# A change to a kernel

A Trainium2 kernel in Tile. Each change is traced through the code before it is run; then its result is given, and at the end why.

## The inputs

From the reference program:

~~~python
D_MODEL = 1024
BATCH = 1
SEQ = 256
DEPTH = 2
CHUNK = 64
Q_BLOCK = 128
HEAD_DIM = 64
N_HEADS_TOTAL = D_MODEL // HEAD_DIM
N_HEADS_B = N_HEADS_TOTAL // 4
N_HEADS_A = (N_HEADS_TOTAL - N_HEADS_B) // 2
N_HEADS_C = N_HEADS_TOTAL - N_HEADS_A - N_HEADS_B
DIFF_QK_DIM = HEAD_DIM // 2
DIFF_V_DIM = HEAD_DIM
WIDTH_A = N_HEADS_A * HEAD_DIM
WIDTH_B = N_HEADS_B * DIFF_V_DIM
WIDTH_C = N_HEADS_C * HEAD_DIM
B_QK_WIDTH = N_HEADS_B * 2 * DIFF_QK_DIM
D_MIX = WIDTH_A + WIDTH_B + WIDTH_C
IN_COLS = 3 * WIDTH_A + 2 * B_QK_WIDTH + WIDTH_B + 3 * WIDTH_C
LEFT_CHUNKS = 8
BAND = (LEFT_CHUNKS + 1) * CHUNK
REL_CLIP = 128
D_FF = 2816
NORM_EPS = 1e-6
NEG_INF = -1e30
FFN_RESIDUAL_WEIGHT = 0.5
kernel_name = "hybrid_chunk_causal_hymba_encoder"
_drawn_inputs = setup_inputs
def setup_inputs(seed: int = 0) -> dict:
    key = jax.random.key(seed)
    ks = jax.random.split(key, 32)
    f32 = jnp.float32
    def nrm(k, shape, scale):
        return jax.random.normal(k, shape, f32) * scale
    def gain(k, shape):
        return 1.0 + 0.05 * jax.random.normal(k, shape, f32)
    L = DEPTH
    return {
        "x": jax.random.normal(ks[0], (BATCH, SEQ, D_MODEL), f32),
        "ffn1_pre_g": gain(ks[1], (L, D_MODEL)),
        "ffn1_w_gate": nrm(ks[2], (L, D_MODEL, D_FF), D_MODEL ** -0.5),
        "ffn1_w_up": nrm(ks[3], (L, D_MODEL, D_FF), D_MODEL ** -0.5),
        "ffn1_w_down": nrm(ks[4], (L, D_FF, D_MODEL), D_FF ** -0.5),
        "ffn1_post_g": gain(ks[5], (L, D_MODEL)),
        "mix_pre_g": gain(ks[6], (L, D_MODEL)),
        "w_in": nrm(ks[7], (L, D_MODEL, IN_COLS), D_MODEL ** -0.5),
        "rel_bias": nrm(ks[8], (L, N_HEADS_A, 2 * REL_CLIP + 1), 0.2),
        "diff_lambda_q1": nrm(ks[9], (L, DIFF_QK_DIM), 0.1),
        "diff_lambda_k1": nrm(ks[10], (L, DIFF_QK_DIM), 0.1),
        "diff_lambda_q2": nrm(ks[11], (L, DIFF_QK_DIM), 0.1),
        "diff_lambda_k2": nrm(ks[12], (L, DIFF_QK_DIM), 0.1),
        "diff_subln_g": gain(ks[13], (L, DIFF_V_DIM)),
        "w_out": nrm(ks[14], (L, D_MIX, D_MODEL), D_MIX ** -0.5),
        "mix_post_g": gain(ks[15], (L, D_MODEL)),
        "ffn2_pre_g": gain(ks[16], (L, D_MODEL)),
        "ffn2_w_gate": nrm(ks[17], (L, D_MODEL, D_FF), D_MODEL ** -0.5),
        "ffn2_w_up": nrm(ks[18], (L, D_MODEL, D_FF), D_MODEL ** -0.5),
        "ffn2_w_down": nrm(ks[19], (L, D_FF, D_MODEL), D_FF ** -0.5),
        "ffn2_post_g": gain(ks[20], (L, D_MODEL)),
    }
def setup_inputs(seed=0):
    import zlib
    import numpy as np
    out = dict(_drawn_inputs(seed))
    spreads = {}
    factors = {'diff_lambda_q1': 3.978, 'diff_lambda_k1': 8.0}
    for name, (base, spread) in spreads.items():
        noise = np.random.default_rng([zlib.crc32(name.encode()), seed]).standard_normal(out[name].shape)
        drawn = base * np.exp(spread * noise) if base else spread * noise
        out[name] = __import__('jax').numpy.asarray(drawn.astype(out[name].dtype))
    for name, factor in factors.items():
        out[name] = (out[name] * factor).astype(out[name].dtype)
    return out
~~~

## The kernel

This version passes the check below.

~~~python
import math
from contextlib import ExitStack
import concourse.bass as bass
import concourse.tile as tile
from concourse import mybir
from concourse._compat import with_exitstack
from concourse.masks import make_identity
F32 = mybir.dt.float32
F32R = mybir.dt.float32r
BF16 = mybir.dt.bfloat16
AF = mybir.ActivationFunctionType
ALU = mybir.AluOpType
AX = mybir.AxisListType
P = 128
SEQ = 256
D = 1024
KT = D // P
DFF = 2816
KF = DFF // P
DEPTH = 2
CLIP = 128
NH_A, NH_B, NH_C = 6, 4, 6
QA, KA, VA = 0, 384, 768
QB, KB, VB = 1152, 1408, 1664
QC, KC, VC = 1920, 2304, 2688
YA, YB, YC = 0, 384, 640
EPS = 1e-6
NEG = -1e30
BIG = 1e30
CH = 1152
NRAW = 4
NSPLIT = 9
TA = 4
class Stream:
    def __init__(self, nc, raw_pool, split_pool):
        self.nc, self.raw_pool, self.split_pool = nc, raw_pool, split_pool
        self.src, self.raw, self.parts = [], {}, {}
        self.loaded = self.cut = self.used = self.piece = 0
    def add(self, ap, kt, n):
        self.src.append((ap, kt, n))
    def load(self):
        i = self.loaded
        if i >= len(self.src):
            return
        ap, kt, n = self.src[i]
        raw = self.raw_pool.tile([P, CH], F32, tag="raw", name=f"raw{i}")
        self.nc.sync.dma_start(raw[:, : kt * n].rearrange("p (k n) -> p k n", n=n), ap)
        self.raw[i] = raw
        self.loaded += 1
    def ahead(self, pieces):
        for _ in range(pieces):
            i = self.cut
            if i >= len(self.src) or i >= self.used + NSPLIT:
                return
            _, kt, n = self.src[i]
            m = kt * n
            if self.piece == 0:
                self.hi = self.split_pool.tile([P, CH], F32R, tag="whi", name=f"whi{i}")
                self.lo = self.split_pool.tile([P, CH], F32R, tag="wlo", name=f"wlo{i}")
            a, b = ((0, m // 2), (m // 2, m))[self.piece]
            raw = self.raw[i]
            self.nc.scalar.copy(self.hi[:, a:b], raw[:, a:b])
            self.nc.vector.tensor_sub(self.lo[:, a:b], raw[:, a:b], self.hi.bitcast(F32)[:, a:b])
            self.piece += 1
            if self.piece == 2:
                self.parts[i] = (
                    self.hi[:, :m].rearrange("p (k n) -> p k n", n=n),
                    self.lo[:, :m].rearrange("p (k n) -> p k n", n=n),
                )
                self.raw.pop(i)
                self.cut, self.piece = i + 1, 0
                self.load()
    def get(self, i):
        return self.parts[i]
    def done(self, n=1):
        for _ in range(n):
            self.parts.pop(self.used)
            self.used += 1
@with_exitstack
def trunk_kernel(
    ctx: ExitStack,
    tc: tile.TileContext,
    x, f1_pre, f1_gate, f1_up, f1_down, f1_post,
    m_pre, w_in, rel_map, lq1, lk1, lq2, lk2, sub_g, w_out, m_post,
    f2_pre, f2_gate, f2_up, f2_down, f2_post,
    out,
):
    nc = tc.nc
    ctx.enter_context(tc.manual_schedule())
    const = ctx.enter_context(tc.tile_pool(name="const", bufs=1))
    raw_pool = ctx.enter_context(tc.tile_pool(name="raw_pool", bufs=NRAW))
    split_pool = ctx.enter_context(tc.tile_pool(name="split_pool", bufs=NSPLIT))
    act = ctx.enter_context(tc.tile_pool(name="act", bufs=1))
    work = ctx.enter_context(tc.tile_pool(name="work", bufs=2))
    small = ctx.enter_context(tc.tile_pool(name="small", bufs=4))
    psum = ctx.enter_context(tc.tile_pool(name="psum", bufs=4, space=bass.MemoryType.PSUM))
    xs = const.tile([P, 2, D], F32, name="xs")
    x_t = x.rearrange("b (t p) d -> (b p) t d", p=P)
    nc.sync.dma_start(xs[:, 0, :512], x_t[:, 0, :512])
    nc.scalar.dma_start(xs[:, 0, 512:], x_t[:, 0, 512:])
    def row_bcast(ap2d, row, n):
        return ap2d[row : row + 1, :n].broadcast_to([P, n])
    norms = []
    for l in range(DEPTH):
        norms += [(f1_pre, f1_post, l), (m_pre, m_post, l), (f2_pre, f2_post, l)]
    pre_tiles, post_tiles = {}, {}
    def load_pre(i):
        if i < len(norms):
            pre_tiles[i] = work.tile([P, D], F32, tag="gpre", name=f"gpre{i}", bufs=1)
            nc.gpsimd.dma_start(pre_tiles[i], row_bcast(norms[i][0], norms[i][2], D))
    def load_post(i):
        if i < len(norms):
            post_tiles[i] = work.tile([P, D], F32, tag="gpost", name=f"gpost{i}", bufs=1)
            nc.gpsimd.dma_start(post_tiles[i], row_bcast(norms[i][1], norms[i][2], D))
    pre_tiles[0] = work.tile([P, D], F32, tag="gpre", name="gpre0", bufs=1)
    nc.scalar.dma_start(pre_tiles[0], row_bcast(f1_pre, 0, D))
    nc.sync.dma_start(xs[:, 1, :], x_t[:, 1, :])
    ident = const.tile([P, P], F32, name="ident")
    make_identity(nc, ident)
    mhalf = const.tile([P, 4], F32, name="mhalf")
    nc.gpsimd.memset(mhalf, -0.5)
    stream = Stream(nc, raw_pool, split_pool)
    def rows(ap, l, k0, k1, c0, c1):
        return ap[l, k0 * P : k1 * P, c0:c1].rearrange("(k p) n -> p k n", p=P)
    def plan_ffn(gate, up, down, l):
        g = {}
        for key, ap, c0 in (("g", gate, 0), ("u", up, 0), ("g", gate, 1), ("u", up, 1)):
            for h in range(2):
                stream.add(rows(ap, l, 4 * h, 4 * h + 4, c0 * 256, c0 * 256 + 256), 4, 256)
        for f in range(4, KF, 2):
            for ap in (gate, up):
                for j in range(2):
                    c = (f + j) * P
                    stream.add(rows(ap, l, 0, KT, c, c + P), KT, P)
        for k in range(KF):
            stream.add(rows(down, l, k, k + 1, 0, D), 1, D)
    V_CUTS = ((0, 3), (3, 6), (6, 8))
    QK_TILES = (
        [c for j in range(3) for c in (QC + j * P, KC + j * P)]
        + [c for j in range(2) for c in (QB + j * P, KB + j * P)]
        + [c for j in range(3) for c in (QA + j * P, KA + j * P)]
    )
    OUT_ORDER = [5, 6, 7, 3, 4, 0, 1, 2]
    def plan_mix(l):
        for c in (VC, VA):
            for k0, k1 in V_CUTS:
                stream.add(rows(w_in, l, k0, k1, c, c + 384), k1 - k0, 384)
        for h in range(2):
            stream.add(rows(w_in, l, 4 * h, 4 * h + 4, VB, VB + 256), 4, 256)
        for c in QK_TILES:
            stream.add(rows(w_in, l, 0, KT, c, c + P), KT, P)
        for k in OUT_ORDER:
            stream.add(rows(w_out, l, k, k + 1, 0, D), 1, D)
    for l in range(DEPTH):
        plan_ffn(f1_gate, f1_up, f1_down, l)
        plan_mix(l)
        plan_ffn(f2_gate, f2_up, f2_down, l)
    for _ in range(NRAW):
        stream.load()
    negmask = const.tile([P, P], F32, name="negmask")
    tri = const.tile([P, P], F32, name="tri")
    ones = const.tile([P, P], F32, name="ones")
    nc.gpsimd.memset(ones, 1.0)
    nc.gpsimd.memset(negmask, 0.0)
    nc.gpsimd.affine_select(out=negmask, in_=negmask, compare_op=ALU.is_gt, fill=NEG, base=0,
                            pattern=[[1, P]], channel_multiplier=-1)
    nc.gpsimd.affine_select(out=tri, in_=ones, compare_op=ALU.is_ge, fill=0.0, base=0,
                            pattern=[[-1, P]], channel_multiplier=1)
    def rstd_of(v, width, name):
        r = small.tile([P, 4], F32, tag="r", name=f"r_{name}")
        nc.gpsimd.tensor_tensor(r[:, :width], v, mhalf[:, :width], ALU.pow)
        return r
    def halves_mean(ss, name):
        v = small.tile([P, 1], F32, tag="v", name=f"v_{name}")
        nc.vector.tensor_scalar(v, ss[:, 0:1], ss[:, 1:2], EPS, ALU.add, ALU.add)
        return v
    HALVES = (slice(0, 512), slice(512, 1024))
    ROOT = 1.0 / 32.0
    def mean_square(src, ss, h, nm):
        junk = work.tile([P, 512], BF16, tag="junk", name=f"junk_{nm}_{h}", bufs=1)
        nc.scalar.activation(junk, src, AF.Square, scale=ROOT, accum_out=ss[:, h : h + 1])
    def split_copy(hi, lo, src):
        nc.scalar.copy(hi, src)
        nc.vector.tensor_sub(lo, src, hi.bitcast(F32))
    class Norm:
        def __init__(self, i, t):
            self.i, self.t, self.nm = i, t, f"{i}_{t}"
        def post(self, banks, weight, slack=lambda k: None, last=None):
            i, t, nm = self.i - 1, self.t, "post" + self.nm
            ss = small.tile([P, 4], F32, tag="ss", name=f"ss_{nm}")
            fg = work.tile([P, D], F32, tag="fg", name=f"fg_{nm}", bufs=1)
            for h in range(2):
                mean_square(banks[h], ss, h, nm)
                nc.vector.scalar_tensor_tensor(fg[:, HALVES[h]], banks[h], weight, post_tiles[i][:, HALVES[h]],
                                               ALU.mult, ALU.mult)
            r = rstd_of(halves_mean(ss, nm), 1, nm)
            slack(0)
            if last is None:
                self.begin_pre()
            for h in range(2):
                nc.vector.scalar_tensor_tensor(xs[:, t, HALVES[h]], fg[:, HALVES[h]], r[:, 0:1],
                                               xs[:, t, HALVES[h]], ALU.mult, ALU.add)
                if last is None:
                    self.half_pre(h)
                else:
                    last(t, h)
            if last is None:
                self.end_pre()
                slack(1)
        def begin_pre(self):
            self.ss = small.tile([P, 4], F32, tag="ss", name=f"sp_{self.nm}")
            self.xg = work.tile([P, D], F32, tag="xg", name=f"xg_{self.nm}", bufs=1)
        def half_pre(self, h):
            t, sl = self.t, HALVES[h]
            mean_square(xs[:, t, sl], self.ss, h, "pre" + self.nm)
            eng = nc.gpsimd if h == 0 else nc.vector
            eng.tensor_mul(self.xg[:, sl], xs[:, t, sl], pre_tiles[self.i][:, sl])
        def end_pre(self):
            self.r = rstd_of(halves_mean(self.ss, "pre" + self.nm), 1, "pre" + self.nm)
        def turn(self, xT):
            xTh, xTl = xT
            t, xg = self.t, self.xg
            nc.vector.tensor_scalar(xg[:, :512], xg[:, :512], self.r[:, 0:1], None, ALU.mult)
            nc.scalar.activation(xg[:, 512:], xg[:, 512:], AF.Copy, scale=self.r[:, 0:1])
            for h in range(2):
                pt = psum.tile([P, 4, P], F32, tag="rot", name=f"pt_{self.nm}_{h}")
                for k in range(4):
                    c = h * 512 + k * P
                    nc.tensor.transpose(pt[:, k, :], xg[:, c : c + P], ident)
                split_copy(xTh[:, 4 * h : 4 * h + 4, t * P : t * P + P],
                           xTl[:, 4 * h : 4 * h + 4, t * P : t * P + P], pt)
    def mm3(ps, ah, al, bh, bl, first, last):
        nc.tensor.matmul(ps, lhsT=ah, rhs=bh, start=first, stop=False)
        nc.tensor.matmul(ps, lhsT=ah, rhs=bl, start=False, stop=False)
        nc.tensor.matmul(ps, lhsT=al, rhs=bh, start=False, stop=last)
    def tokens_out(ps, xTh, xTl, chunks, t):
        k, total = 0, sum(stream.src[c][1] for c in chunks)
        ts = slice(t * P, t * P + P)
        for c in chunks:
            wh, wl = stream.get(c)
            for j in range(stream.src[c][1]):
                mm3(ps, xTh[:, k, ts], xTl[:, k, ts], wh[:, j, :], wl[:, j, :], k == 0, k == total - 1)
                k += 1
    def cols_out(ps, xTh, xTl, c):
        wh, wl = stream.get(c)
        for k in range(KT):
            mm3(ps, wh[:, k, :], wl[:, k, :], xTh[:, k, :], xTl[:, k, :], k == 0, k == KT - 1)
    def down(i, aTh, aTl, order, tail, weight, early):
        n, c0 = len(order), stream.used
        banks = [[psum.tile([P, 512], F32, tag="acc", name=f"acc{i}_{t}_{h}") for h in range(2)] for t in range(2)]
        def one(j, t):
            wh, wl = stream.get(c0 + j)
            k = order[j]
            ts = slice(t * P, t * P + P)
            for h in range(2):
                mm3(banks[t][h], aTh[:, k, ts], aTl[:, k, ts], wh[:, 0, HALVES[h]], wl[:, 0, HALVES[h]],
                    j == 0, j == n - 1)
        for j in range(n - tail):
            one(j, 0)
            one(j, 1)
            stream.done()
            early(j, 0)
            stream.ahead(6)
        for j in range(n - tail, n):
            one(j, 0)
            early(j, 0)
        if i + 1 == 3 * DEPTH:
            def store(t, h):
                nc.sync.dma_start(out_t[:, t, HALVES[h]], xs[:, t, HALVES[h]])
            for t in range(2):
                Norm(i + 1, t).post(banks[t], weight, last=store)
                if t == 0:
                    for j in range(n - tail, n):
                        one(j, 1)
                        stream.done()
            return None
        n0, n1 = Norm(i + 1, 0), Norm(i + 1, 1)
        n0.post(banks[0], weight)
        for j in range(n - tail, n - 1):
            one(j, 1)
            stream.done()
        xT = new_xT(i + 1)
        n0.turn(xT)
        one(n - 1, 1)
        stream.done()
        stream.ahead(4)
        n1.post(banks[1], weight, slack=lambda k: stream.ahead(2))
        load_post(i + 1)
        return xT, lambda: n1.turn(xT)
    def new_xT(i):
        return (
            act.tile([P, KT, SEQ], F32R, tag="xTh", name=f"xTh{i}"),
            act.tile([P, KT, SEQ], F32R, tag="xTl", name=f"xTl{i}"),
        )
    def ffn(i, xT, turn1):
        xTh, xTl = xT
        c = stream.used
        hTh = act.tile([P, KF, SEQ], F32R, tag="bigh", name=f"hTh{i}")
        hTl = act.tile([P, KF, SEQ], F32R, tag="bigl", name=f"hTl{i}")
        pairs = [[c, c + 1], [c + 2, c + 3], [c + 4, c + 5], [c + 6, c + 7]]
        def gate(p, t):
            pg = psum.tile([P, 256], F32, tag="rot", name=f"pg{i}_{p}_{t}")
            tokens_out(pg, xTh, xTl, pairs[2 * p], t)
            sg = work.tile([P, 512], F32, tag="ta", bufs=TA, name=f"sgt{i}_{p}_{t}")
            nc.scalar.activation(sg[:, :256], pg, AF.Silu)
            return sg
        def up(sg, p, t):
            pu = psum.tile([P, 256], F32, tag="rot", name=f"pu{i}_{p}_{t}")
            tokens_out(pu, xTh, xTl, pairs[2 * p + 1], t)
            h = work.tile([P, 512], F32, tag="tb", bufs=TA, name=f"ht{i}_{p}_{t}")
            nc.vector.tensor_mul(h[:, :256], sg[:, :256], pu)
            return h
        def token_close(h, p, t):
            pt = psum.tile([P, 2, P], F32, tag="rot", name=f"pth{i}_{p}_{t}")
            for j in range(2):
                nc.tensor.transpose(pt[:, j, :], h[:, j * P : j * P + P], ident)
            split_copy(hTh[:, 2 * p : 2 * p + 2, t * P : t * P + P],
                       hTl[:, 2 * p : 2 * p + 2, t * P : t * P + P], pt)
        sg00 = gate(0, 0)
        stream.ahead(1)
        h00 = up(sg00, 0, 0)
        sg10 = gate(1, 0)
        turn1()
        token_close(h00, 0, 0)
        stream.ahead(2)
        sg01 = gate(0, 1)
        stream.done(2)
        stream.ahead(4)
        h01 = up(sg01, 0, 1)
        stream.done(2)
        stream.ahead(4)
        sg11 = gate(1, 1)
        stream.done(2)
        stream.ahead(4)
        token_close(h01, 0, 1)
        h10 = up(sg10, 1, 0)
        h11 = up(sg11, 1, 1)
        stream.done(2)
        stream.ahead(4)
        token_close(h10, 1, 0)
        load_pre(i + 1)
        closing = [(h11, 1, 1)]
        for f in range(4, KF, 2):
            cc = stream.used
            pg = psum.tile([P, 2, SEQ], F32, tag="rot", name=f"pg{i}_{f}")
            for j in range(2):
                cols_out(pg[:, j, :], xTh, xTl, cc + j)
            while closing:
                token_close(*closing.pop())
            sg = work.tile([P, 512], F32, tag="ta", bufs=TA, name=f"sg{i}_{f}")
            nc.scalar.activation(sg, pg.rearrange("p a b -> p (a b)"), AF.Silu)
            stream.done(2)
            stream.ahead(6)
            pu = psum.tile([P, 2, SEQ], F32, tag="rot", name=f"pu{i}_{f}")
            for j in range(2):
                cols_out(pu[:, j, :], xTh, xTl, cc + 2 + j)
            h = work.tile([P, 512], F32, tag="tb", bufs=TA, name=f"h{i}_{f}")
            nc.vector.tensor_mul(h, sg, pu.rearrange("p a b -> p (a b)"))
            hv = h.rearrange("p (a b) -> p a b", a=2)
            split_copy(hTh[:, f : f + 2, :], hTl[:, f : f + 2, :], hv)
            stream.done(2)
            stream.ahead(6)
        return down(i, hTh, hTl, list(range(KF)), 6, 0.5, lambda j, k: None)
    def mix(i, l, xT, turn1):
        xTh, xTl = xT
        lam_init = 0.8 - 0.6 * math.exp(-0.3 * l)
        big = act.tile([P, KF, SEQ], F32, tag="bigh", name=f"big{l}")
        qkT = big[:, :16, :]
        vyb = act.tile([P, 4 * D + NH_A * SEQ], F32, tag="bigl", name=f"vyb{l}")
        v = vyb[:, : 2 * D].rearrange("p (t d) -> p t d", t=2)
        y = vyb[:, 2 * D : 4 * D].rearrange("p (t d) -> p t d", t=2)
        c = stream.used
        vgroups = [(YC, [c, c + 1, c + 2], 384, "acc"), (YA, [c + 3, c + 4, c + 5], 384, "acc"),
                   (YB, [c + 6, c + 7], 256, "rot")]
        def values(g, t):
            y0, chunks, n, tag = vgroups[g]
            pv = psum.tile([P, 512], F32, tag=tag, name=f"pv{l}_{g}_{t}")
            tokens_out(pv[:, :n], xTh, xTl, chunks, t)
            (nc.scalar.copy if g != 1 else nc.vector.tensor_copy)(v[:, t, y0 : y0 + n], pv[:, :n])
        values(0, 0)
        stream.ahead(2)
        values(1, 0)
        turn1()
        stream.ahead(2)
        nc.scalar.preload_act_table_set("natural_log_exp_and_others")
        values(0, 1)
        stream.done(3)
        stream.ahead(6)
        values(1, 1)
        stream.done(3)
        stream.ahead(6)
        values(2, 0)
        values(2, 1)
        stream.done(2)
        stream.ahead(6)
        alibi, dist, dneg = big[:, 16 : 16 + NH_B, :], big[:, 20, :], big[:, 21, :]
        nc.gpsimd.iota(dist, pattern=[[-1, SEQ]], base=P, channel_multiplier=1,
                       allow_small_or_imprecise_dtypes=True)
        nc.vector.scalar_tensor_tensor(dneg, dist, -1.0, dist, ALU.mult, ALU.min)
        for h in range(NH_B):
            slope = 2.0 ** (-8.0 * (h + 1) / NH_B)
            nc.gpsimd.tensor_scalar(out=alibi[:, h, :], in0=dneg, scalar1=slope, scalar2=None, op0=ALU.mult)
        nc.gpsimd.memset(alibi[0:64, :, 192:256], NEG)
        biasA = vyb[:, 4 * D :].rearrange("p (h s) -> p h s", h=NH_A)
        nc.gpsimd.dma_start(biasA, rel_map[l])
        nc.gpsimd.memset(biasA[0:64, :, 192:256], NEG)
        lt = work.tile([P, 512], F32, tag="tc", bufs=2, name=f"lt{l}")
        lv = lt[:, :128].rearrange("p (a b) -> p a b", b=32)
        for j, ap in enumerate((lq1, lk1, lq2, lk2)):
            nc.gpsimd.dma_start(lv[:, j, :], row_bcast(ap, l, 32))
        gsub = small.tile([P, 64], F32, tag="gsub", name=f"gsub{l}", bufs=1)
        nc.gpsimd.dma_start(gsub, row_bcast(sub_g, l, 64))
        lp = lt[:, 128:192].rearrange("p (a b) -> p a b", b=32)
        ls = small.tile([P, 4], F32, tag="ls", name=f"ls{l}", bufs=1)
        for m in range(2):
            nc.vector.tensor_mul(lp[:, m, :], lv[:, 2 * m, :], lv[:, 2 * m + 1, :])
        nc.vector.tensor_reduce(ls[:, 0:2], lp, AX.X, ALU.add)
        nc.scalar.activation(ls[:, 2:4], ls[:, 0:2], AF.Exp)
        nlam = small.tile([P, 1], F32, tag="nlam", name=f"nlam{l}", bufs=1)
        nc.vector.tensor_sub(nlam, ls[:, 3:4], ls[:, 2:3])
        nc.vector.tensor_scalar(nlam, nlam, -lam_init, None, ALU.add)
        nc.vector.tensor_scalar(gsub, gsub, 1.0 - lam_init, None, ALU.mult)
        load_pre(i + 1)
        def project(f):
            pp = psum.tile([P, SEQ], F32, tag="rot", name=f"pp{l}_{f}")
            cols_out(pp, xTh, xTl, stream.used)
            if f % 2 == 0:
                nc.scalar.activation(qkT[:, f, :], pp, AF.Copy, scale=(32 ** -0.5 if 6 <= f < 10 else 0.125))
            else:
                nc.scalar.copy(qkT[:, f, :], pp)
        def head_c(h):
            nm = f"c{l}_{h}"
            fq, fk, b = 2 * (h // 2), 2 * (h // 2) + 1, 64 * (h % 2)
            q, k = qkT[b : b + 64, fq, :], qkT[b : b + 64, fk, :]
            s = psum.tile([P, 384], F32, tag="acc", name=f"s_{nm}")
            nc.tensor.matmul(s[:, 0:256], lhsT=k[:, 0:P], rhs=q, start=True, stop=True)
            nc.tensor.matmul(s[:, 256:384], lhsT=k[:, P:SEQ], rhs=q[:, P:SEQ], start=True, stop=True)
            z = work.tile([P, 512], F32, tag="ta", bufs=TA, name=f"z_{nm}")[:, :384]
            zv = z.rearrange("p (a b) -> p a b", b=P)
            sv = s.rearrange("p (a b) -> p a b", b=P)
            nc.vector.tensor_add(zv[:, 0:3:2, :], sv[:, 0:3:2, :], negmask.unsqueeze(1).broadcast_to([P, 2, P]))
            nc.vector.tensor_copy(zv[:, 1, :], sv[:, 1, :])
            e = work.tile([P, 512], F32, tag="tb", bufs=TA, name=f"e_{nm}")[:, :384]
            nc.scalar.activation(e, z, AF.Abs)
            nc.scalar.activation(e, e, AF.Exp, scale=-1.0)
            nc.scalar.activation(e, e, AF.Ln, bias=1.0)
            sp = work.tile([P, 512], F32, tag="tc", bufs=2, name=f"sp_{nm}")[:, :384]
            nc.vector.scalar_tensor_tensor(sp, z, 0.0, e, ALU.max, ALU.add)
            yield
            u = psum.tile([P, 384], F32, tag="acc", name=f"u_{nm}")
            nc.tensor.matmul(u[:, 0:P], lhsT=tri, rhs=sp[:, 0:P], start=True, stop=True)
            nc.tensor.matmul(u[:, P:256], lhsT=tri, rhs=sp[:, P:256], start=True, stop=False)
            nc.tensor.matmul(u[:, P:256], lhsT=ones, rhs=sp[:, 256:384], start=False, stop=True)
            nc.tensor.matmul(u[:, 256:384], lhsT=tri, rhs=sp[:, 256:384], start=True, stop=True)
            nc.vector.tensor_sub(z, z, u)
            nc.scalar.activation(e, z, AF.Exp)
            yield
            o = psum.tile([P, 2, 64], F32, tag="acc", name=f"o_{nm}")
            vs = slice(YC + 64 * h, YC + 64 * h + 64)
            nc.tensor.matmul(o[:, 0, :], lhsT=e[:, 0:P], rhs=v[:, 0, vs], start=True, stop=True)
            nc.tensor.matmul(o[:, 1, :], lhsT=e[:, P:256], rhs=v[:, 0, vs], start=True, stop=False)
            nc.tensor.matmul(o[:, 1, :], lhsT=e[:, 256:384], rhs=v[:, 1, vs], start=False, stop=True)
            nc.scalar.copy(y[:, :, vs], o)
            yield
        def soft(nm, s, bias, tag):
            p = work.tile([P, 512], F32, tag=tag, bufs=TA, name=f"p_{nm}")[:, :384]
            st = small.tile([P, 4], F32, tag="st" + tag, name=f"st_{nm}")
            for t, (a, b) in enumerate(((0, P), (P, 384))):
                nc.vector.tensor_add(p[:, a:b], s[:, a:b], bias[:, SEQ - (b - a) : SEQ])
                nc.vector.tensor_reduce(st[:, t : t + 1], p[:, a:b], AX.X, ALU.max, negate=True)
                nc.scalar.activation(p[:, a:b], p[:, a:b], AF.Exp, bias=st[:, t : t + 1],
                                     accum_out=st[:, 2 + t : 3 + t])
            return p, st
        def weighted(nm, p, vs, tag):
            pT = psum.tile([P, 3, P], F32, tag=tag, name=f"pT_{nm}")
            for j in range(3):
                nc.tensor.transpose(pT[:, j, :], p[:, j * P : j * P + P], ident)
            w = work.tile([P, 4, P], F32, tag="tc", bufs=2, name=f"wT_{nm}")[:, :3, :]
            nc.scalar.copy(w, pT)
            yield
            o = psum.tile([P, 2, 64], F32, tag=tag, name=f"o_{nm}")
            nc.tensor.matmul(o[:, 0, :], lhsT=w[:, 0, :], rhs=v[:, 0, vs], start=True, stop=True)
            nc.tensor.matmul(o[:, 1, :], lhsT=w[:, 1, :], rhs=v[:, 0, vs], start=True, stop=False)
            nc.tensor.matmul(o[:, 1, :], lhsT=w[:, 2, :], rhs=v[:, 1, vs], start=False, stop=True)
            yield o
        def scores(nm, q, k, tag):
            s = psum.tile([P, 384], F32, tag=tag, name=f"s_{nm}")
            nc.tensor.matmul(s[:, 0:P], lhsT=q[:, 0:P], rhs=k[:, 0:P], start=True, stop=True)
            nc.tensor.matmul(s[:, P:384], lhsT=q[:, P:SEQ], rhs=k, start=True, stop=True)
            return s
        def head_b(h):
            fq, fk = 6 + 2 * (h // 2), 7 + 2 * (h // 2)
            ps = []
            for m in range(2):
                b = 64 * (h % 2) + 32 * m
                s = scores(f"b{l}_{h}_{m}", qkT[b : b + 32, fq, :], qkT[b : b + 32, fk, :], "acc")
                ps.append(soft(f"b{l}_{h}_{m}", s, alibi[:, h, :], ("ta", "tb")[m]))
            (p0, st0), (p1, st1) = ps
            ri = small.tile([P, 4], F32, tag="ri", name=f"rib{l}_{h}")
            nc.vector.reciprocal(ri[:, 0:2], st0[:, 2:4])
            nc.vector.reciprocal(ri[:, 2:4], st1[:, 2:4])
            fac = small.tile([P, 2], F32, tag="fac", name=f"fac{l}_{h}")
            nc.vector.scalar_tensor_tensor(fac, st0[:, 2:4], nlam, ri[:, 2:4], ALU.mult, ALU.mult)
            for t, (a, b) in enumerate(((0, P), (P, 384))):
                nc.vector.scalar_tensor_tensor(p0[:, a:b], p1[:, a:b], fac[:, t : t + 1], p0[:, a:b],
                                               ALU.mult, ALU.add)
            yield
            vs = slice(YB + 64 * h, YB + 64 * h + 64)
            o = None
            for o in weighted(f"b{l}_{h}", p0, vs, "acc"):
                if o is None:
                    yield
            for t in range(2):
                nc.vector.tensor_scalar(y[:, t, vs], o[:, t, :], ri[:, t : t + 1], None, ALU.mult)
            yield
        def subnorm():
            for t in range(2):
                yb = y[:, t, YB : YB + 256].rearrange("p (h d) -> p h d", h=NH_B)
                sq = work.tile([P, 2 * NH_B, 64], F32, tag="ta", bufs=TA, name=f"sq{l}_{t}")[:, :NH_B, :]
                nc.vector.tensor_mul(sq, yb, yb)
                ss = small.tile([P, 4], F32, tag="ss", name=f"sb{l}_{t}")
                nc.vector.tensor_reduce(ss, sq, AX.X, ALU.add)
                nc.vector.tensor_scalar(ss, ss, 1.0 / 64, EPS, ALU.mult, ALU.add)
                r = rstd_of(ss, 4, f"sub{l}_{t}")
                nc.vector.tensor_mul(sq, yb, r.unsqueeze(2).broadcast_to([P, NH_B, 64]))
                nc.vector.tensor_mul(yb, sq, gsub.unsqueeze(1).broadcast_to([P, NH_B, 64]))
        def head_a(h):
            nm = f"a{l}_{h}"
            fq, fk, b = 10 + 2 * (h // 2), 11 + 2 * (h // 2), 64 * (h % 2)
            s = scores(nm, qkT[b : b + 64, fq, :], qkT[b : b + 64, fk, :], "rot")
            p, st = soft(nm, s, biasA[:, h, :], "ta")
            ri = small.tile([P, 2], F32, tag="ri", name=f"ria{l}_{h}")
            nc.vector.reciprocal(ri, st[:, 2:4])
            yield
            vs = slice(YA + 64 * h, YA + 64 * h + 64)
            o = None
            for o in weighted(nm, p, vs, "rot"):
                if o is None:
                    yield
            for t in range(2):
                nc.scalar.activation(y[:, t, vs], o[:, t, :], AF.Copy, scale=ri[:, t : t + 1])
            yield
        def turn(k, yTh, yTl):
            pt = psum.tile([P, 2, P], F32, tag="rot", name=f"pty{l}_{k}")
            for t in range(2):
                nc.tensor.transpose(pt[:, t, :], y[:, t, k * P : k * P + P], ident)
            split_copy(yTh[:, k, :], yTl[:, k, :], pt.rearrange("p a b -> p (a b)"))
        heads = [head_c(h) for h in range(NH_C)] + [head_b(h) for h in range(NH_B)] + [head_a(h) for h in range(NH_A)]
        steps = {}
        for n, (kind, h) in enumerate([("c", h) for h in range(NH_C)] + [("b", h) for h in range(NH_B)]
                                      + [("a", h) for h in range(NH_A)]):
            for k, gap in enumerate((0, 2, 3) if kind != "b" else (0, 3, 4)):
                steps.setdefault(2 + n + gap, []).append((k, n))
        def slot(f):
            for k, n in sorted(steps.get(f, []), reverse=True):
                next(heads[n])
            if f == 2 + NH_C + NH_B + 4:
                subnorm()
        for f in range(16):
            project(f)
            slot(f)
            stream.done()
            stream.ahead(6)
        yTh, yTl = new_xT(f"y{l}")
        turn(5, yTh, yTl)
        slot(16)
        def early(j, k):
            if j == 0:
                slot(17)
                turn(6, yTh, yTl)
            elif j == 1:
                slot(18)
                turn(7, yTh, yTl)
                turn(3, yTh, yTl)
            elif j == 2:
                slot(19)
                turn(4, yTh, yTl)
                turn(0, yTh, yTl)
            elif j == 3:
                slot(20)
                turn(1, yTh, yTl)
            elif j == 4:
                turn(2, yTh, yTl)
                nc.scalar.preload_act_table_set("silu_and_others")
        return down(i, yTh, yTl, OUT_ORDER, 5, 1.0, early)
    out_t = out.rearrange("b (t p) d -> (b p) t d", p=P)
    nc.scalar.preload_act_table_set("silu_and_others")
    first = [Norm(0, t) for t in range(2)]
    cur = new_xT(0)
    for t in range(2):
        first[t].begin_pre()
        for h in range(2):
            first[t].half_pre(h)
        first[t].end_pre()
        if t == 0:
            first[t].turn(cur)
            stream.ahead(4)
    stream.ahead(8)
    load_post(0)
    turn1 = lambda: first[1].turn(cur)
    for i in range(3 * DEPTH):
        after = mix(i, i // 3, cur, turn1) if i % 3 == 1 else ffn(i, cur, turn1)
        if after is not None:
            cur, turn1 = after
_INS = [
    "x", "ffn1_pre_g", "ffn1_w_gate", "ffn1_w_up", "ffn1_w_down", "ffn1_post_g",
    "mix_pre_g", "w_in", "rel_map", "diff_lambda_q1", "diff_lambda_k1", "diff_lambda_q2",
    "diff_lambda_k2", "diff_subln_g", "w_out", "mix_post_g",
    "ffn2_pre_g", "ffn2_w_gate", "ffn2_w_up", "ffn2_w_down", "ffn2_post_g",
]
_OUTS = [((1, SEQ, D), "float32")]
def kernel(**inputs):
    import numpy as _np
    import concourse.bacc as _bacc
    import concourse.tile as _tile
    from concourse import mybir as _mybir
    from concourse.bass_utils import run_bass_kernel_spmd as _run
    nc = _bacc.Bacc("TRN2", target_bir_lowering=False, num_devices=1)
    rb = _np.asarray(inputs["rel_bias"])
    dist = _np.clip(P + _np.arange(P)[:, None] - _np.arange(SEQ)[None, :], -CLIP, CLIP) + CLIP
    inputs = dict(inputs, rel_map=rb[:, :, dist].transpose(0, 2, 1, 3))
    arrays, args = {}, []
    for name in _INS:
        a = _np.ascontiguousarray(inputs[name])
        arrays[f"in_{name}_dram"] = a
        args.append(nc.dram_tensor(f"in_{name}_dram", a.shape, _mybir.dt.from_np(a.dtype), kind="ExternalInput").ap())
    for i, (shape, dtype) in enumerate(_OUTS):
        dt = _mybir.dt.from_np(_np.dtype(dtype))
        args.append(nc.dram_tensor(f"out_{i}_dram", shape, dt, kind="ExternalOutput").ap())
    with _tile.TileContext(nc) as tc:
        trunk_kernel(tc, *args)
    r = _run(nc, [arrays], core_ids=[0])
    got = tuple(r.results[0][f"out_{i}_dram"] for i in range(len(_OUTS)))
    return got[0]
~~~

## The check

Each version is built for the chip and then run in the instruction-level simulator with its race detector on. The run must end, and the outputs must be finite and agree with the reference within bounds. A version can fail by a data race, a semaphore race, a deadlock, NaN or inf, wrong values, a read of memory that it has not written, or a refusal by the build. The simulator fills memory that was never written with NaN and refuses most reads of bytes that still belong to an earlier tile. Tile gives a tile its slot at its first write; tiles of one tag take their slots in the order in which the code first writes them, while other ready work may be reordered; a deadlock over slots is found when the kernel is built.

## Change 1, to the kernel above

~~~diff
--- before.py
+++ after.py
@@ -36,6 +36,7 @@
         self.nc, self.raw_pool, self.split_pool = nc, raw_pool, split_pool
         self.src, self.raw, self.parts = [], {}, {}
         self.loaded = self.cut = self.used = self.piece = 0
+        self.spare, self.in_spare = [], set()
     def add(self, ap, kt, n):
         self.src.append((ap, kt, n))
     def load(self):
@@ -50,13 +51,19 @@
     def ahead(self, pieces):
         for _ in range(pieces):
             i = self.cut
-            if i >= len(self.src) or i >= self.used + NSPLIT:
+            if i >= len(self.src):
                 return
+            if self.piece == 0:
+                if i < self.used + NSPLIT + len(self.in_spare):
+                    self.hi = self.split_pool.tile([P, CH], F32R, tag="whi", name=f"whi{i}")
+                    self.lo = self.split_pool.tile([P, CH], F32R, tag="wlo", name=f"wlo{i}")
+                elif self.spare:
+                    self.hi, self.lo = self.spare.pop(0)
+                    self.in_spare.add(i)
+                else:
+                    return
             _, kt, n = self.src[i]
             m = kt * n
-            if self.piece == 0:
-                self.hi = self.split_pool.tile([P, CH], F32R, tag="whi", name=f"whi{i}")
-                self.lo = self.split_pool.tile([P, CH], F32R, tag="wlo", name=f"wlo{i}")
             a, b = ((0, m // 2), (m // 2, m))[self.piece]
             raw = self.raw[i]
             self.nc.scalar.copy(self.hi[:, a:b], raw[:, a:b])
@@ -75,6 +82,7 @@
     def done(self, n=1):
         for _ in range(n):
             self.parts.pop(self.used)
+            self.in_spare.discard(self.used)
             self.used += 1
 @with_exitstack
 def trunk_kernel(
@@ -92,7 +100,7 @@
     split_pool = ctx.enter_context(tc.tile_pool(name="split_pool", bufs=NSPLIT))
     act = ctx.enter_context(tc.tile_pool(name="act", bufs=1))
     work = ctx.enter_context(tc.tile_pool(name="work", bufs=2))
-    small = ctx.enter_context(tc.tile_pool(name="small", bufs=4))
+    small = ctx.enter_context(tc.tile_pool(name="small", bufs=3))
     psum = ctx.enter_context(tc.tile_pool(name="psum", bufs=4, space=bass.MemoryType.PSUM))
     xs = const.tile([P, 2, D], F32, name="xs")
     x_t = x.rearrange("b (t p) d -> (b p) t d", p=P)
@@ -189,11 +197,14 @@
             i, t, nm = self.i - 1, self.t, "post" + self.nm
             ss = small.tile([P, 4], F32, tag="ss", name=f"ss_{nm}")
             fg = work.tile([P, D], F32, tag="fg", name=f"fg_{nm}", bufs=1)
+            def gained(h):
+                nc.vector.scalar_tensor_tensor(fg[:, HALVES[h]], banks[h], weight, post_tiles[i][:, HALVES[h]],
+                                               ALU.mult, ALU.mult)
             for h in range(2):
                 mean_square(banks[h], ss, h, nm)
-                nc.vector.scalar_tensor_tensor(fg[:, HALVES[h]], banks[h], weight, post_tiles[i][:, HALVES[h]],
-                                               ALU.mult, ALU.mult)
+            gained(0)
             r = rstd_of(halves_mean(ss, nm), 1, nm)
+            gained(1)
             slack(0)
             if last is None:
                 self.begin_pre()
@@ -217,11 +228,12 @@
             eng.tensor_mul(self.xg[:, sl], xs[:, t, sl], pre_tiles[self.i][:, sl])
         def end_pre(self):
             self.r = rstd_of(halves_mean(self.ss, "pre" + self.nm), 1, "pre" + self.nm)
+            xg = self.xg
+            nc.vector.tensor_scalar(xg[:, :512], xg[:, :512], self.r[:, 0:1], None, ALU.mult)
+            nc.scalar.activation(xg[:, 512:], xg[:, 512:], AF.Copy, scale=self.r[:, 0:1])
         def turn(self, xT):
             xTh, xTl = xT
             t, xg = self.t, self.xg
-            nc.vector.tensor_scalar(xg[:, :512], xg[:, :512], self.r[:, 0:1], None, ALU.mult)
-            nc.scalar.activation(xg[:, 512:], xg[:, 512:], AF.Copy, scale=self.r[:, 0:1])
             for h in range(2):
                 pt = psum.tile([P, 4, P], F32, tag="rot", name=f"pt_{self.nm}_{h}")
                 for k in range(4):
@@ -245,7 +257,7 @@
         wh, wl = stream.get(c)
         for k in range(KT):
             mm3(ps, wh[:, k, :], wl[:, k, :], xTh[:, k, :], xTl[:, k, :], k == 0, k == KT - 1)
-    def down(i, aTh, aTl, order, tail, weight, early):
+    def down(i, aTh, aTl, order, tail, weight, early, free):
         n, c0 = len(order), stream.used
         banks = [[psum.tile([P, 512], F32, tag="acc", name=f"acc{i}_{t}_{h}") for h in range(2)] for t in range(2)]
         def one(j, t):
@@ -253,7 +265,7 @@
             k = order[j]
             ts = slice(t * P, t * P + P)
             for h in range(2):
-                mm3(banks[t][h], aTh[:, k, ts], aTl[:, k, ts], wh[:, 0, HALVES[h]], wl[:, 0, HALVES[h]],
+                mm3(banks[t][h], aTh(k)[:, 0, ts], aTl(k)[:, 0, ts], wh[:, 0, HALVES[h]], wl[:, 0, HALVES[h]],
                     j == 0, j == n - 1)
         for j in range(n - tail):
             one(j, 0)
@@ -261,9 +273,11 @@
             stream.done()
             early(j, 0)
             stream.ahead(6)
+        free()
         for j in range(n - tail, n):
             one(j, 0)
             early(j, 0)
+            stream.ahead(4)
         if i + 1 == 3 * DEPTH:
             def store(t, h):
                 nc.sync.dma_start(out_t[:, t, HALVES[h]], xs[:, t, HALVES[h]])
@@ -283,10 +297,11 @@
         n0.turn(xT)
         one(n - 1, 1)
         stream.done()
-        stream.ahead(4)
-        n1.post(banks[1], weight, slack=lambda k: stream.ahead(2))
-        load_post(i + 1)
-        return xT, lambda: n1.turn(xT)
+        n1.post(banks[1], weight, slack=lambda k: stream.ahead(1))
+        def turn1():
+            n1.turn(xT)
+            load_post(i + 1)
+        return xT, turn1
     def new_xT(i):
         return (
             act.tile([P, KT, SEQ], F32R, tag="xTh", name=f"xTh{i}"),
@@ -295,8 +310,19 @@
     def ffn(i, xT, turn1):
         xTh, xTl = xT
         c = stream.used
-        hTh = act.tile([P, KF, SEQ], F32R, tag="bigh", name=f"hTh{i}")
-        hTl = act.tile([P, KF, SEQ], F32R, tag="bigl", name=f"hTl{i}")
+        hh, hl = [], []
+        def new_h():
+            hh.extend([act.tile([P, 4096], F32R, tag="bigh1", name=f"hh1_{i}"),
+                       act.tile([P, 1536], F32R, tag="bigh2", name=f"hh2_{i}")])
+            hl.extend([act.tile([P, 3584], F32R, tag="bigl1", name=f"hl1_{i}"),
+                       act.tile([P, 2048], F32R, tag="bigl2", name=f"hl2_{i}")])
+        def tiles(pair, first, k, n=1):
+            part, k = (0, k) if k < first else (1, k - first)
+            return pair[part][:, k * SEQ : (k + n) * SEQ].rearrange("p (k t) -> p k t", t=SEQ)
+        def hT_hi(k, n=1):
+            return tiles(hh, 16, k, n)
+        def hT_lo(k, n=1):
+            return tiles(hl, 14, k, n)
         pairs = [[c, c + 1], [c + 2, c + 3], [c + 4, c + 5], [c + 6, c + 7]]
         def gate(p, t):
             pg = psum.tile([P, 256], F32, tag="rot", name=f"pg{i}_{p}_{t}")
@@ -314,26 +340,24 @@
             pt = psum.tile([P, 2, P], F32, tag="rot", name=f"pth{i}_{p}_{t}")
             for j in range(2):
                 nc.tensor.transpose(pt[:, j, :], h[:, j * P : j * P + P], ident)
-            split_copy(hTh[:, 2 * p : 2 * p + 2, t * P : t * P + P],
-                       hTl[:, 2 * p : 2 * p + 2, t * P : t * P + P], pt)
+            ts = slice(t * P, t * P + P)
+            split_copy(hT_hi(2 * p, 2)[:, :, ts], hT_lo(2 * p, 2)[:, :, ts], pt)
         sg00 = gate(0, 0)
-        stream.ahead(1)
         h00 = up(sg00, 0, 0)
         sg10 = gate(1, 0)
         turn1()
-        token_close(h00, 0, 0)
-        stream.ahead(2)
         sg01 = gate(0, 1)
         stream.done(2)
-        stream.ahead(4)
         h01 = up(sg01, 0, 1)
         stream.done(2)
         stream.ahead(4)
         sg11 = gate(1, 1)
         stream.done(2)
         stream.ahead(4)
+        new_h()
+        token_close(h00, 0, 0)
+        h10 = up(sg10, 1, 0)
         token_close(h01, 0, 1)
-        h10 = up(sg10, 1, 0)
         h11 = up(sg11, 1, 1)
         stream.done(2)
         stream.ahead(4)
@@ -357,18 +381,18 @@
             h = work.tile([P, 512], F32, tag="tb", bufs=TA, name=f"h{i}_{f}")
             nc.vector.tensor_mul(h, sg, pu.rearrange("p a b -> p (a b)"))
             hv = h.rearrange("p (a b) -> p a b", a=2)
-            split_copy(hTh[:, f : f + 2, :], hTl[:, f : f + 2, :], hv)
+            split_copy(hT_hi(f, 2), hT_lo(f, 2), hv)
             stream.done(2)
             stream.ahead(6)
-        return down(i, hTh, hTl, list(range(KF)), 6, 0.5, lambda j, k: None)
+        def free():
+            hh1, hl1 = hh[0], hl[0]
+            stream.spare = [(hh1[:, :CH], hh1[:, CH : 2 * CH]), (hl1[:, :CH], hl1[:, CH : 2 * CH]),
+                            (hh1[:, 2 * CH : 3 * CH], hl1[:, 2 * CH : 3 * CH])]
+        return down(i, hT_hi, hT_lo, list(range(KF)), 6, 0.5, lambda j, k: None, free)
     def mix(i, l, xT, turn1):
         xTh, xTl = xT
         lam_init = 0.8 - 0.6 * math.exp(-0.3 * l)
-        big = act.tile([P, KF, SEQ], F32, tag="bigh", name=f"big{l}")
-        qkT = big[:, :16, :]
-        vyb = act.tile([P, 4 * D + NH_A * SEQ], F32, tag="bigl", name=f"vyb{l}")
-        v = vyb[:, : 2 * D].rearrange("p (t d) -> p t d", t=2)
-        y = vyb[:, 2 * D : 4 * D].rearrange("p (t d) -> p t d", t=2)
+        v = act.tile([P, 2, D], F32, tag="bigl2", name=f"v{l}")
         c = stream.used
         vgroups = [(YC, [c, c + 1, c + 2], 384, "acc"), (YA, [c + 3, c + 4, c + 5], 384, "acc"),
                    (YB, [c + 6, c + 7], 256, "rot")]
@@ -393,34 +417,41 @@
         values(2, 1)
         stream.done(2)
         stream.ahead(6)
-        alibi, dist, dneg = big[:, 16 : 16 + NH_B, :], big[:, 20, :], big[:, 21, :]
-        nc.gpsimd.iota(dist, pattern=[[-1, SEQ]], base=P, channel_multiplier=1,
-                       allow_small_or_imprecise_dtypes=True)
-        nc.vector.scalar_tensor_tensor(dneg, dist, -1.0, dist, ALU.mult, ALU.min)
-        for h in range(NH_B):
-            slope = 2.0 ** (-8.0 * (h + 1) / NH_B)
-            nc.gpsimd.tensor_scalar(out=alibi[:, h, :], in0=dneg, scalar1=slope, scalar2=None, op0=ALU.mult)
-        nc.gpsimd.memset(alibi[0:64, :, 192:256], NEG)
-        biasA = vyb[:, 4 * D :].rearrange("p (h s) -> p h s", h=NH_A)
-        nc.gpsimd.dma_start(biasA, rel_map[l])
-        nc.gpsimd.memset(biasA[0:64, :, 192:256], NEG)
-        lt = work.tile([P, 512], F32, tag="tc", bufs=2, name=f"lt{l}")
-        lv = lt[:, :128].rearrange("p (a b) -> p a b", b=32)
-        for j, ap in enumerate((lq1, lk1, lq2, lk2)):
-            nc.gpsimd.dma_start(lv[:, j, :], row_bcast(ap, l, 32))
+        qkT = act.tile([P, 16, SEQ], F32, tag="bigh1", name=f"qkT{l}")
+        big2 = act.tile([P, 6, SEQ], F32, tag="bigh2", name=f"big2_{l}")
+        yb = act.tile([P, 2 * D + NH_A * SEQ], F32, tag="bigl1", name=f"yb{l}")
+        y = yb[:, : 2 * D].rearrange("p (t d) -> p t d", t=2)
+        biasA = yb[:, 2 * D :].rearrange("p (h s) -> p h s", h=NH_A)
+        alibi, dist, dneg = big2[:, :NH_B, :], big2[:, 4, :], big2[:, 5, :]
+        lt = small.tile([P, 192], F32, tag="lt", bufs=1, name=f"lt{l}")
+        lv, lp = lt[:, :128].rearrange("p (a b) -> p a b", b=32), lt[:, 128:].rearrange("p (a b) -> p a b", b=32)
         gsub = small.tile([P, 64], F32, tag="gsub", name=f"gsub{l}", bufs=1)
-        nc.gpsimd.dma_start(gsub, row_bcast(sub_g, l, 64))
-        lp = lt[:, 128:192].rearrange("p (a b) -> p a b", b=32)
         ls = small.tile([P, 4], F32, tag="ls", name=f"ls{l}", bufs=1)
-        for m in range(2):
-            nc.vector.tensor_mul(lp[:, m, :], lv[:, 2 * m, :], lv[:, 2 * m + 1, :])
-        nc.vector.tensor_reduce(ls[:, 0:2], lp, AX.X, ALU.add)
-        nc.scalar.activation(ls[:, 2:4], ls[:, 0:2], AF.Exp)
         nlam = small.tile([P, 1], F32, tag="nlam", name=f"nlam{l}", bufs=1)
-        nc.vector.tensor_sub(nlam, ls[:, 3:4], ls[:, 2:3])
-        nc.vector.tensor_scalar(nlam, nlam, -lam_init, None, ALU.add)
-        nc.vector.tensor_scalar(gsub, gsub, 1.0 - lam_init, None, ALU.mult)
-        load_pre(i + 1)
+        def fetch_small():
+            nc.gpsimd.iota(dist, pattern=[[-1, SEQ]], base=P, channel_multiplier=1,
+                           allow_small_or_imprecise_dtypes=True)
+            for j, ap in enumerate((lq1, lk1, lq2, lk2)):
+                nc.gpsimd.dma_start(lv[:, j, :], row_bcast(ap, l, 32))
+            nc.gpsimd.dma_start(gsub, row_bcast(sub_g, l, 64))
+            nc.gpsimd.dma_start(biasA, rel_map[l])
+        def make_alibi():
+            nc.vector.scalar_tensor_tensor(dneg, dist, -1.0, dist, ALU.mult, ALU.min)
+            for h in range(NH_B):
+                slope = 2.0 ** (-8.0 * (h + 1) / NH_B)
+                nc.gpsimd.tensor_scalar(out=alibi[:, h, :], in0=dneg, scalar1=slope, scalar2=None, op0=ALU.mult)
+            nc.gpsimd.memset(alibi[0:64, :, 192:256], NEG)
+            nc.gpsimd.memset(biasA[0:64, :, 192:256], NEG)
+        def make_lambda():
+            for m in range(2):
+                nc.vector.tensor_mul(lp[:, m, :], lv[:, 2 * m, :], lv[:, 2 * m + 1, :])
+            nc.vector.tensor_reduce(ls[:, 0:2], lp, AX.X, ALU.add)
+            nc.scalar.activation(ls[:, 2:4], ls[:, 0:2], AF.Exp)
+            nc.vector.tensor_sub(nlam, ls[:, 3:4], ls[:, 2:3])
+            nc.vector.tensor_scalar(nlam, nlam, -lam_init, None, ALU.add)
+            nc.vector.tensor_scalar(gsub, gsub, 1.0 - lam_init, None, ALU.mult)
+            load_pre(i + 1)
+        setup = {0: fetch_small, 2: make_alibi, 4: make_lambda}
         def project(f):
             pp = psum.tile([P, SEQ], F32, tag="rot", name=f"pp{l}_{f}")
             cols_out(pp, xTh, xTl, stream.used)
@@ -559,6 +590,8 @@
         for f in range(16):
             project(f)
             slot(f)
+            if f in setup:
+                setup[f]()
             stream.done()
             stream.ahead(6)
         yTh, yTl = new_xT(f"y{l}")
@@ -582,7 +615,10 @@
             elif j == 4:
                 turn(2, yTh, yTl)
                 nc.scalar.preload_act_table_set("silu_and_others")
-        return down(i, yTh, yTl, OUT_ORDER, 5, 1.0, early)
+        def free():
+            sp = act.tile([P, 4096], F32R, tag="bigh1", name=f"spare{l}")
+            stream.spare = [(sp[:, 1024 * k : 1024 * k + 1024], sp[:, 1024 * k + 1024 : 1024 * k + 2048]) for k in (0, 2)]
+        return down(i, lambda k: yTh[:, k : k + 1, :], lambda k: yTl[:, k : k + 1, :], OUT_ORDER, 5, 1.0, early, free)
     out_t = out.rearrange("b (t p) d -> (b p) t d", p=P)
     nc.scalar.preload_act_table_set("silu_and_others")
     first = [Norm(0, t) for t in range(2)]
~~~

### Trace

1. The diff, hunk by hunk.
- `Stream`: `spare` and `in_spare` are added. `ahead` tests the limit only at piece 0 and may cut into a spare pair. `done` discards the index.
- `small`: bufs 4 to 3, touching tags `r`, `v`, `ss`, `stta`, `sttb`, `ri`, `fac`.
- `Norm.post`: the second `fg` half moves after `rstd_of`. The two scalings of `xg` move from `turn` to `end_pre`.
- `down`: operands become functions of k, `free()` is called before the tail, `ahead(4)` is added in the tail, `load_post` moves into the returned `turn1`.
- `ffn`: `bigh`/`bigl` split into `bigh1`, `bigh2`, `bigl1`, `bigl2`. `new_h()` and the first close move after `gate(1, 1)`. A `free` offers three pairs.
- `mix`: `v` in `bigl2`, `qkT` in `bigh1`, `big2` in `bigh2`, `yb` in `bigl1`, a new `lt` tag. Setup is spread over projections 0, 2, 4. A `free` offers two pairs from a new `bigh1` tile.

2. Do ffn spares overwrite live hT? `free()` follows j = 0..15, with `order` = 0..21. The tail reads k = 16..21. `hT_hi` puts k < 16 in `hh[0]` and `hT_lo` puts k < 14 in `hl[0]`, so both first parts are already consumed. Columns end at 3456, inside 4096 and 3584. The widest mix chunk is 3 * 384 = 1152 = CH. No overlap with live data.

3. Does the stream count hold? At `free()`, used = c0+16 and cut = c0+25. Tail trip 1 cuts 25 and 26 into spares, since 25 < 25 and then 26 < 26 are false. Trip 2 cuts 27. Then 28 < 28 is false and the list is empty, so `ahead` returns. Ordinary tiles in flight stay at nine: 12 minus 3. In the last layer `i >= len(self.src)` returns first. Before that, no stale pair stays in the list.

4. Are spare weights read before the tile is replaced? After an ffn they hold relative chunks 3, 4, 5. In `mix` these are the VA group, done at `values(1, 1)`, before `qkT` is written. In a following ffn they are read by `up(sg01, 0, 1)` and both `gate(1, ...)` calls, all ahead of `new_h()`. After `mix`, used = c0+3 and cut = c0+12, so relative chunks 4 and 5 go to spares. Each is 1024 wide and fits exactly in `sp`. Both are read by `gate(1, 1)` at the latest. The last `qkT` score read is slot 17, at j = 0, before `free()`. Closed by program order and slot release.

5. Space, in bytes per partition. const: 8192 + 4 * 512 + 32 = 10272. raw 18432. split 82944. act: 45056 + 16384 = 61440. work: 4 * 4096 + 1024 + 8192 + 8192 + 4096 = 37888. Sum 210976. small: 7 * 3 * 32 = 672, plus `ls`, `nlam`, `gsub` 320, plus `lt` 768, makes 1760. Total 212736 against about 208 KiB = 212992, per the Trainium skill's SBUF page. It fits by 256 bytes on these lines; any constants the builder adds are unseen.

6. Norm changes. `xg` has one slot. `n0.turn` reads it before `n1.begin_pre` creates the next, and at the start `first[0].turn` also precedes `first[1].begin_pre`. `end_pre` scales both halves after both `half_pre` calls. `load_post(i + 1)` is issued in the next layer's `turn1`, after `n1.post` has read the old gains and before the next `down`. These all close.

7. Setup moves. `dist`, `lv`, `gsub`, `biasA` are filled at f = 0. `alibi` is finished at f = 2 and first read at slot 8; `nlam` at f = 4, also first read at slot 8. `gsub` is scaled before `subnorm` at slot 16. Every writer precedes its reader.

8. Does three slots suffice for short-lived small tags? `v`, `ss` and `r` are written and consumed within one call chain, at most two at once. `st` and `fac` are finished inside a head's first step. These survive the cut.

9. And `ri`, which crosses a `yield`? `head_b` writes it in step 0: `nc.vector.reciprocal(ri[:, 0:2], st0[:, 2:4])`. It reads it in step 2: `nc.vector.tensor_scalar(y[:, t, vs], o[:, t, :], ri[:, t : t + 1], None, ALU.mult)`. The gaps for kind b are `(0, 3, 4)`, and b heads are n = 6..9.
- b0: step 0 at slot 8, step 1 at 11, step 2 at 12.
- b1: 9, 12, 13. b2: 10, 13, 14. b3: 11, 14, 15.
Slot 11 runs b0's step 1, then b3's step 0. By then `rib` 0, 1, 2 hold all three slots and none has had its last read. `rib` 3 needs `rib` 0's slot.

10. Can generator order free b0 earlier? The second `next` stops in `weighted` after the `w` copy, whose bare `yield` gives None. Only the third `next` obtains `o` and runs the two reads of `ri`. That is slot 12, after `project(12)`. With four slots the old pool fits exactly: at slot 12 `sorted(..., reverse=True)` runs b0's step 2 before a0's step 0, leaving b1, b2, b3, a0.

11. Could the order be relaxed? The kernel enters `tc.manual_schedule()`, so the written order is taken as the engine order. The write of `rib` 3 and the reads of `rib` 0 are both VectorE instructions, and the skill's PSUM page gives that queue as strict FIFO. The write waits for a release that needs a later instruction of the same queue. A scheduler free to hoist b0's step 2 could escape, since that step does not depend on b3's write of `ri`.

12. Weighing. The spare-weight reuse closes by counts and read order, and space closes narrowly. The fault met first is tag `ri`: four tiles live across slots 8 to 12 with three slots, in the first `mix`. A slot cycle there is expected to stop the build as a deadlock. The remaining doubt is whether other work may be moved ahead.

Verdict before the run: it deadlocks (chance of passing: 12 in 100).

### Result

The version deadlocked.

~~~text
DeadlockException: Deadlock detected!
Tile raw98_3221 (needed by I-3222, InstDMACopy from kernel.py::48) is waiting for a slot of tag 'raw' of pool 'raw_pool' (bufs=4); all of that tag's slots are held by raw94_2934, raw95_3009, raw96_3084, raw97_3152.
Tile rib0_3_3208 (needed by I-3209, InstReciprocal from kernel.py::531) is waiting for a slot of tag 'ri' of pool 'small' (bufs=3); all of that tag's slots are held by rib0_0_2996, rib0_1_3071, rib0_2_3139.
If the tiles on a line above must be live at the same time, raise bufs= for their tag or give some of them another tag.
  line 666, in kernel: with _tile.TileContext(nc) as tc:
~~~

## Trying a fix

Step 9 found this fault. The message's second line is its case: `rib0_3` waits for tag `ri` with bufs=3, held by `rib0_0`, `rib0_1` and `rib0_2`. The `raw98` line follows from it. `ri` needs four slots again; `fac`, finished within step 0, can give one up.

~~~diff
--- before.py
+++ after.py
@@ -528,8 +528,8 @@
                 ps.append(soft(f"b{l}_{h}_{m}", s, alibi[:, h, :], ("ta", "tb")[m]))
             (p0, st0), (p1, st1) = ps
-            ri = small.tile([P, 4], F32, tag="ri", name=f"rib{l}_{h}")
+            ri = small.tile([P, 4], F32, tag="ri", bufs=4, name=f"rib{l}_{h}")
             nc.vector.reciprocal(ri[:, 0:2], st0[:, 2:4])
             nc.vector.reciprocal(ri[:, 2:4], st1[:, 2:4])
-            fac = small.tile([P, 2], F32, tag="fac", name=f"fac{l}_{h}")
+            fac = small.tile([P, 2], F32, tag="fac", bufs=2, name=f"fac{l}_{h}")
             nc.vector.scalar_tensor_tensor(fac, st0[:, 2:4], nlam, ri[:, 2:4], ALU.mult, ALU.mult)
             for t, (a, b) in enumerate(((0, P), (P, 384))):
@@ -561,5 +561,5 @@
             s = scores(nm, qkT[b : b + 64, fq, :], qkT[b : b + 64, fk, :], "rot")
             p, st = soft(nm, s, biasA[:, h, :], "ta")
-            ri = small.tile([P, 2], F32, tag="ri", name=f"ria{l}_{h}")
+            ri = small.tile([P, 2], F32, tag="ri", bufs=4, name=f"ria{l}_{h}")
             nc.vector.reciprocal(ri, st[:, 2:4])
             yield
~~~

At slot 11 the fourth slot takes `rib` 3. At slot 12 b0's last read comes before `ria` 0, and later slots never hold more than four. `fac` is written and last read on VectorE before the next head starts, so two slots serve. One 32-byte slot is added and one removed, so the total stays 212736. The doubts are whether that total fits beside unseen constants, and a fault in the spare pairs that the deadlock hid. Chance of passing: 87 in 100.

The patched version passed the check.

The run confirms that four slots for `ri` and two for `fac` let the build finish and the outputs agree; the patched version was not run on a chip. It cures the fault for the check. It takes the cut to `bufs=3` back for `ri` alone and lowers `fac` from three slots to two. The space margin was not measured, and no run tested the spare pairs alone. The code shows no other place to mend.

## Why change 1 failed

The deciding rule is in the task's text, and its wait is in the message too: tiles of one tag are first written in code order, and a new tile waits while all slots of its tag are held; this deadlocks when the read that would free a slot cannot be moved ahead of the waiting write, as here on VectorE in the written order. Tag `ri` has no `bufs` of its own in the failing version, so it took the pool's cut.

Before the change `bufs=4` just covered these lines. The `raw` wait is a knock-on: the cut that would free a slot is written after slot 11, in `stream.ahead(6)`.

On a chip. The build stops while the instructions are being ordered, so no program exists and nothing reaches a chip.

The trace in hindsight. Steps 9 and 10 decided it, and they hold. Step 11 rested partly on a guess, that `tc.manual_schedule()` keeps the written order on the engine; nothing printed defines it. The deadlock settles the doubt left in step 12: b0's last read was not hoisted ahead of b3's write.

The patched version keeps the spare pairs and the moved setup, so the conclusions of steps 2 to 4 and 6 to 8 are borne out together in the simulator. By the padding of step 5 its total is unchanged, and that total fitted. The `raw` wait was not foreseen.

To carry over. When a pool's default `bufs` is cut, count for each tag the tiles alive at once, above all those held across a `yield` in staggered generators, from the slot of first write to the slot of last read.
